# A change to a kernel

A Trainium2 kernel in raw Bass. Each change is traced through the code before it is run; then its result is given, and at the end why.

## The inputs

From the reference program:

~~~python
D_MODEL = 1024
BATCH = 1
SEQ = 512
DEPTH = 1
DEC_BATCH = 8
DEC_SEQ = 4
PAST_LEN = 4096
PAGE_SIZE = 128
H_RET = 4
DK_RET = D_MODEL // H_RET
DV_RET = 2 * DK_RET
D_RET_QK = H_RET * DK_RET
D_RET_V = H_RET * DV_RET
RET_CHUNK = 128
ROPE_BASE = 10000.0
GN_EPS = 1e-5
D_RNN = 1536
RNN_BLOCK = 128
N_RNN_BLOCKS = D_RNN // RNN_BLOCK
CONV_W = 4
LRU_C = 8.0
D_FF = -(-8 * D_MODEL // (3 * 256)) * 256
RMS_EPS = 1e-6
IN_WIDTHS = (D_RET_QK, D_RET_QK, D_RET_V, D_RET_V, D_RNN, D_RNN)
N_IN = sum(IN_WIDTHS)
SPLITS = tuple(int(s) for s in np.cumsum(IN_WIDTHS)[:-1])
kernel_name = "retnet_rglru_parallel_gated_decoder_step"
~~~

The reference program's inputs, by name, type and shape:

~~~text
x_prompt: float32 [1, 512, 1024]
x_sample: float32 [8, 4, 1024]
state_ret: float32 [1, 8, 4, 256, 512]
state_rnn_h: float32 [1, 8, 1536]
state_rnn_conv: float32 [1, 8, 3, 1536]
c_prompt: float32 [1, 1024]
c_sample: float32 [8, 1024]
w_ada: float32 [1, 1024, 6144]
b_ada: float32 [1, 6144]
norm_pre_mix: float32 [1, 1024]
norm_post_mix: float32 [1, 1024]
norm_pre_ffn: float32 [1, 1024]
norm_post_ffn: float32 [1, 1024]
w_in: float32 [1, 1024, 9216]
ret_gn_w: float32 [1, 2048]
w_br_ret: float32 [1, 2048, 1024]
conv_w: float32 [1, 4, 1536]
conv_b: float32 [1, 1536]
w_rg_a: float32 [1, 12, 128, 128]
b_rg_a: float32 [1, 1536]
w_rg_x: float32 [1, 12, 128, 128]
b_rg_x: float32 [1, 1536]
lru_param: float32 [1, 1536]
w_br_rnn: float32 [1, 1536, 1024]
w_mgate: float32 [1, 1024, 2048]
b_mgate: float32 [1, 2048]
w_out: float32 [1, 1024, 1024]
w_ffn_in: float32 [1, 1024, 5632]
w_ffn_out: float32 [1, 2816, 1024]
~~~

## The kernel

This version passes the check below. Parts that the changes do not touch are left out, as marked.

~~~python
from contextlib import ExitStack
import math
import numpy as np
import concourse.bass as bass
from concourse import mybir
ALU = mybir.AluOpType
ACT = mybir.ActivationFunctionType
F32 = mybir.dt.float32
F32R = mybir.dt.float32r
P = 128
D = 1024
KD = D // P
SEQ = 512
NB = 8
TS = 4
NS = NB * TS
T = SEQ + NS
HALF = T // 2
NSEQ = 1 + NB
PAST = 4096
H = 4
DK = 256
DV = 512
DR = 1536
# ... lines 25 to 28 left out
ET = DV // P
# ... lines 30 to 32 left out
VEC = {}
# ... lines 34 to 37 left out
    VEC[_name] = (_at, _n)
    _at += _n
NVEC = _at
CON = {}
# ... lines 42 to 47 left out
RAW = 2
STATES = 3
ADA_RING = 3
# ... lines 51 to 62 stand in the diff
    def __init__(self):
        self.slabs = []
        self.slab = {}
        self.tile = {}
        self.place = []
        self.kinds = {}
# ... lines 69 to 72 left out
        self.tile_end = {}
        self.bank = {}
        self.uses = [0] * 8
        self.pair = {}
        self.pair_uses = [0] * 4
# ... lines 78 to 85 stand in the diff
        if kind != "early":
            self.ringed.append(len(self.slabs))
        self.slabs.append((key, cols))
    def step(self, slab_key, tile_key=None):
        self.steps += 1
        if slab_key is not None:
            self.slab_end[self.slab[slab_key]] = self.steps
        if tile_key is not None:
            self.tile_end[tile_key] = self.steps
# ... lines 95 to 99 left out
        for side, key in enumerate(keys):
# ... lines 101 to 107 left out
        self.bank[key] = (b, self.uses[b])
        self.uses[b] += 1
    def use_pair(self, key, p):
        self.pair[key] = (p, self.pair_uses[p])
        self.pair_uses[p] += 1
# ... lines 113 to 116 left out
    after = {("v", 0): [], ("v", 1): ["tv0"], ("v", 2): ["tv1"], ("v", 3): ["tv2"], ("k", 0): ["tv3", "tvs"],
             ("q", 0): ["tk"]}
# ... lines 119 to 131 left out
        tiles += [("br", m) for m in range(KD)]
    return tiles + [("g", e) for e in range(ET)]
# ... lines 134 to 141 stand in the diff
    return (n - 2, n - 1) if n and n % 2 == 0 else ()
def recurrences_at(n):
# ... lines 144 to 148 left out
def make_plan():
    pl = Plan()
    ring = [0]
# ... lines 152 to 164 stand in the diff
        pl.add_tile(("br", h, m))
        pl.step(("br", h, m // 2, "w"), ("br", h, m))
# ... lines 167 to 172 left out
    def unit(h, name):
# ... lines 174 to 191 left out
        elif name[0] == "b":
            for d in range(2):
                bank(("sn", h, int(name[1]), d))
        elif name == "os":
# ... lines 196 to 204 stand in the diff
            pl.use_pair(("r", n - 1), 2)
            pl.use_pair(("i", n - 1), 3)
        pl.whole(("gr", n), 1, [KD])
# ... lines 208 to 210 left out
    pl.use_pair(("i", NR - 1), 3)
    for m in range(KD):
        pl.add_tile(("bn", m))
# ... lines 214 to 221 stand in the diff
            if name == "br":
                br_tile(h - 1, i)
# ... lines 224 to 249 left out
    for key in (("post", 0), ("pre2", 0), ("post", 1), ("pre2", 1)):
# ... lines 251 to 261 left out
    last = ("fo", KD - 1)
# ... lines 263 to 266 left out
    for i in range(len(FO_PARTS)):
        pl.step((*last, "w", i), (*last, 1))
    for half in range(2):
        bank(("post2", half))
# ... lines 271 to 278 stand in the diff
        return w["w_gb"][key[1]]
    if kind == "bn":
        return w["w_brnn"][key[1], key[3]]
    if kind in "qkvg":
# ... lines 283 to 289 left out
    if kind in ("fg", "fu"):
# ... lines 291 to 293 left out
def hybrid_layer_kernel(nc, w, out):
    pl = make_plan()
    def val(table, key):
        at, n = table[key]
        return slice(at, at + n)
    with ExitStack() as top:
        def sem(name):
            return top.enter_context(nc.semaphore(name))
        def sb(ctx, name, shape, dt=F32):
            return ctx.enter_context(nc.sbuf_tensor(name, shape, dt))
        ps = top.enter_context(nc.psum_tensor("ps", [P, 8, 512], F32))
        h_hi = sb(top, "h_hi", [P, KD, T], F32R)
        h_lo = sb(top, "h_lo", [P, KD, T], F32R)
        raw = sb(top, "raw", [P, RAW, COLS])
        w_hi = sb(top, "w_hi", [P, RING, COLS], F32R)
        w_lo = sb(top, "w_lo", [P, RING, COLS], F32R)
# ... lines 310 to 316 stand in the diff
        eps_rms = sb(top, "eps_rms", [P, 1])
# ... lines 318 to 337 stand in the diff
        y_hi = sb(rnn, "y_hi", [P, NR, T], F32R)
        y_lo = sb(rnn, "y_lo", [P, NR, T], F32R)
        xp = sb(rnn, "xp", [P, 2, 3 + SEQ])
# ... lines 341 to 401 left out
        a_lo = sb(ffn, "a_lo", [P, NF, T], F32R)
# ... lines 403 to 409 stand in the diff
        cosin_in, dec_in, xres_in = sem("cosin_in"), sem("dec_in"), sem("xres_in")
# ... lines 411 to 415 left out
        hi_ready, lo_ready = sem("hi_ready"), sem("lo_ready")
        multiplied = sem("multiplied")
# ... lines 418 to 420 left out
        pair_full = {b: sem(f"pair_full{b}") for b in (2, 3)}
# ... lines 422 to 428 stand in the diff
        rs_ready, x_scaled = sem("rs_ready"), sem("x_scaled")
# ... lines 430 to 433 left out
        sig_c, lru_e = sem("sig_c"), sem("lru_e")
# ... lines 435 to 445 left out
        def vcol(name, i, n=1):
            a = VEC[name][0] + i
            return vec[:, a:a + n]
        def ccol(name, i=0, n=None, rows=P):
            a, k = CON[name]
            n = k if n is None else n
            return con[0:rows, a + i:a + i + n]
# ... lines 453 to 466 left out
        def parts_of(i):
            kind, n = pl.place[i]
            if kind == "early":
                return early_hi[:, n, :], early_lo[:, n, :], None
            r = pl.ringed.index(i)
            return w_hi[:, r % RING, :], w_lo[:, r % RING, :], pl.ringed[r - RING] if r >= RING else None
        def samples(ap):
            return ap[:, SEQ:T].rearrange("p (b t) -> p b t", t=TS)
        def wait_tile(eng, key):
            eng.wait_ge(multiplied, pl.tile_end[key])
        def took(key):
            return taken[pl.tile[key] % 2], pl.tile[key] // 2 + 1
        def wait_took(eng, key):
            eng.wait_ge(*took(key))
        def wait_full(eng, key):
            b, u = pl.bank[key]
            eng.wait_ge(bank_full[b], u + 1)
# ... lines 484 to 486 left out
        def wait_freed(eng, key):
            eng.wait_ge(*freed(key))
        def wait_pair(eng, key):
            p, u = pl.pair[key]
            eng.wait_ge(pair_full[p], u + 1)
        def pair_freed(key):
            p, u = pl.pair[key]
            return pair_free[p], u + 1
        def states_stored(eng):
            for i in range(STATES):
                eng.wait_ge(s_stored[i], 16 * len(range(i, H * NB, STATES)))
            for i in range(2):
                eng.wait_ge(f_stored[i], 16 * H)
# ... lines 500 to 503 left out
        def raw_slab(i):
# ... lines 505 to 520 stand in the diff
        def rnn_memory_free(eng):
# ... lines 522 to 528 stand in the diff
            def done(self, ins, signal=None, value=None, wait=True):
                signal = self.step if signal is None else signal
# ... lines 531 to 533 left out
                if wait:
                    self.eng.wait_ge(signal, value)
# ... lines 536 to 542 stand in the diff
                    key, cols = pl.slabs[i]
                    place, loaded, _, last = raw_slab(i)
                    if last is not None:
                        sp.wait_ge(lo_ready, last + 1)
                    sp.dma_start(place[:, 0:cols], slab_source(w, key)).then_inc(loaded, 16)
                    nxt[0] += 1
            def load_x(i):
                sp.dma_start(x_in[:, 2 * i:2 * i + 2, :], w["x"][:, 2 * i:2 * i + 2, :]).then_inc(x_loaded[i], 16)
            sp.dma_start(con[:], w["con"]).then_inc(con_in, 16)
            load_x(0)
# ... lines 553 to 567 stand in the diff
            load_to(pl.slab[("v", 0, 1, "w", 0)])
            rnn_memory_free(sp)
            sp.dma_start(cosin[:], w["cosin"]).then_inc(cosin_in, 16)
            for h in range(H):
                load_to(pl.slab[("k", h, 0, "w", 0)])
                if h:
                    wait_freed(sp, ("sc", h - 1, JT - 1))
                sp.dma_start(dec[:], w["dec"][h]).then_inc(dec_in, 16)
            load_to(pl.slab[("wo", KD - 2 * EARLY, "w", 0)])
            sp.wait_ge(mix_ready, KD)
            states_stored(sp)
            sp.dma_start(xr_[:], w["x"]).then_inc(xres_in, 16)
            load_to(len(pl.slabs) - 1)
            for half in range(2):
                for k in range(KD):
                    sp.wait_ge(y_done, KD * half + k + 1)
                    sp.dma_start(out["y"][:, k, cols_of(half)], xr_[:, k, cols_of(half)]).then_inc(stored, 16)
            sp.wait_ge(stored, 16 * (1 + 2 * KD))
        @block.tensor
        def _(pe):
# ... lines 588 to 605 left out
            def project(key, parts, hi, lo, ready=None, base=0, after=None, before_last=None, before_tile=None):
                claim(key)
                k, total = 0, sum(parts)
                for i, n in enumerate(parts):
                    s = pl.slab[(*key, "w", i)]
                    pe.wait_ge(lo_ready, s + 1)
# ... lines 612 to 619 left out
                    mm.then_inc(multiplied, 1)
# ... lines 621 to 624 left out
            def take_bank(key):
# ... lines 626 to 628 left out
                return ps[:, b, :], bank_full[b]
            def take_pair(key):
                p, u = pl.pair[key]
# ... lines 632 to 666 stand in the diff
                    take_bank(("pre2", half))
                dst, full = ps[:, pl.bank[("pre2", half)][0], :], bank_full[pl.bank[("pre2", half)][0]]
                for k in ks:
                    pe.wait_ge(xsq_ready, KD * half + k + 1)
                    mm = nc.tensor.matmul(dst[:, 0:HALF], ccol("ones"), x1_sq[:, k, :], start=k == 0, stop=k == KD - 1)
                if k == KD - 1:
                    mm.then_inc(full, 1)
            def total_half(name, half, value):
                pe.wait_ge(norm_summed, value)
                dst, full = take_bank((name, half))
                nc.tensor.matmul(dst[:, 0:HALF], ccol("ones"), rsn[:, cols_of(half)], start=True,
                                 stop=True).then_inc(full, 1)
            pe.wait_ge(con_in, 16)
            for k in range(KD):
                pe.wait_ge(sq_ready, k + 1)
                for half in range(2):
                    mm = nc.tensor.matmul(ps[:, 6 + half, 0:HALF], ccol("ones"),
                                          sq_in[:, k, half * HALF:(half + 1) * HALF],
# ... lines 685 to 698 stand in the diff
                pe.wait_ge(xc_ready, n + 1)
                for g, name in enumerate(("r", "i")):
                    dst, full = take_pair((name, n))
                    for half in range(2):
# ... lines 703 to 715 stand in the diff
                if n == NR - 1:
                    recurrent_gates(n)
                for m in GATE_TILES.get(n, ()):
# ... lines 719 to 731 stand in the diff
                s = pl.slab[("br", h, m // 2, "w")]
                pe.wait_ge(lo_ready, s + 1)
# ... lines 734 to 738 left out
                mm.then_inc(multiplied, 1)
            def total(keys, src, ready, value):
                pe.wait_ge(ready, value)
                for half, key in enumerate(keys):
                    dst, full = take_bank(key)
                    nc.tensor.matmul(dst[:, 0:HALF], ccol("ones"), src[:, half * HALF:(half + 1) * HALF],
                                     start=True, stop=True).then_inc(full, 1)
# ... lines 746 to 749 left out
            def turn_v(h, e):
                wait_took(pe, ("v", h, e))
                dst, full = take_bank(("tv", h, e))
                for j in range(JT):
                    mm = nc.tensor.transpose(dst[:, j * P:(j + 1) * P], vf[:, e % 2, j * P:(j + 1) * P], ccol("ident"))
                mm.then_inc(full, 1)
            def turn_samples(key, src, n):
                dst, full = take_bank(key)
                for d in range(n):
                    mm = nc.tensor.transpose(dst[0:3 * NS, d * P:(d + 1) * P], src[:, d, :], ccol("ident"))
                mm.then_inc(full, 1)
            def turn_k(h):
                pe.wait_ge(k_ready, h + 1)
                for half in range(2):
                    dst, full = take_bank(("tk", h, half))
# ... lines 765 to 769 left out
                    mm.then_inc(full, 1)
                pe.wait_ge(k3_ready, h + 1)
                turn_samples(("tks", h), k3, 2)
            def score(h):
                pe.wait_ge(q_ready, h + 1)
                for j in range(JT):
                    dst, full = take_bank(("sc", h, j))
# ... lines 777 to 780 left out
                dst, full = take_bank(("scs", h))
# ... lines 782 to 785 left out
            def outputs(h, tiles):
# ... lines 787 to 790 left out
                for o in tiles:
                    dst, full = take_bank(("o", h, o))
                    for j in range(JT):
                        mm = nc.tensor.matmul(dst[:, j * P:SEQ], v_tok[:, j, o * P:(o + 1) * P],
                                              scores(j), start=j == 0, stop=j == JT - 1,
                                              skip_group_check=True)
                    mm.then_inc(full, 1)
            def final_state(h):
                for half in range(2):
                    wait_freed(pe, ("tk", h, half))
                for d in range(2):
                    dst, full = take_bank(("fs", h, d))
# ... lines 803 to 806 left out
            def sample(h, b):
# ... lines 808 to 814 left out
                at = 2 * NS * b
                for d in range(2):
# ... lines 817 to 819 left out
                    mm = nc.tensor.matmul(ps[0:NS, 7, :], q_st[:, d, at:at + NS], s_lo[:, e], start=False, stop=False,
                                          skip_group_check=True)
# ... lines 822 to 825 left out
                for d in range(2):
                    dst, full = take_bank(("sn", h, b, d))
# ... lines 828 to 830 left out
            def within_samples(h):
                wait_freed(pe, ("scs", h))
                wait_freed(pe, ("tvs", h))
                nc.tensor.matmul(ps[0:NS, 7, :], pms[:, :], v_raw[0:NS, :], start=False, stop=True,
                                 skip_group_check=True).then_inc(bank_full[7], 1)
            def turn_outputs(h):
                wait_freed(pe, ("os7", h))
                dst, full = take_bank(("os", h))
# ... lines 839 to 922 left out
            last = ("fo", KD - 1)
# ... lines 924 to 939 left out
        def _(act):
            own = Own(act, act_step)
            do = own.done
            nxt = [0]
            A = nc.scalar.activation
            def split_to(s):
                while nxt[0] <= s and nxt[0] < len(pl.slabs):
                    i = nxt[0]
                    cols = pl.slabs[i][1]
                    src, loaded, value, _ = raw_slab(i)
                    act.wait_ge(loaded, value)
                    hi, _, last = parts_of(i)
                    if last is not None:
                        act.wait_ge(multiplied, pl.slab_end[last])
                    A(hi[:, 0:cols], src[:, 0:cols], ACT.Copy).then_inc(hi_ready, 1)
                    nxt[0] += 1
            def ahead(key, part=0):
                split_to(pl.slab[(*key, "w", part)] + AHEAD)
            def evacuate(key, dst, func=ACT.Copy, **kw):
                wait_tile(act, key)
                do(A(halves(dst), out_tile(key), func, **kw), *took(key), wait=False)
            def hi_of_first(part):
                act.wait_ge(samples_ready, part + 1)
                for k in range(part * KD // 2, (part + 1) * KD // 2):
                    if k % 2:
                        x = x_in[:, k, 0:SEQ]
                        do(A(x, x, ACT.Identity, scale=scale1[:, k, 0:1], bias=mod[:, k, 0:1]))
                    else:
                        act.wait_ge(modulated, k // 2 + 1)
                    do(A(h_hi[:, k, :], x_in[:, k, :], ACT.Copy), h_hi_ready, wait=False)
# ... lines 970 to 974 left out
            def square_input(i):
                act.wait_ge(x_loaded[i], 16)
                for k in (2 * i, 2 * i + 1):
# ... lines 978 to 1002 stand in the diff
                    act.wait_ge(ix_ready, n - 1)
# ... lines 1004 to 1012 left out
                do(A(u, rr[:, n % 2, :], ACT.Tanh, scale=c4[:, n:n + 1]), u_ready)
            def roots(tiles):
                for n in tiles:
# ... lines 1016 to 1028 stand in the diff
                if n >= 2:
                    act.wait_ge(xc_ready, n - 1)
# ... lines 1031 to 1033 left out
                wait_tile(act, ("xr", n))
                t = out_tile(("xr", n))
                do(A(halves(xc[:, n % 2, :]), t, ACT.Identity, scale=vcol("conv_w", 4 * n + 3), bias=vcol("conv_b", n)),
                   wait=False)
                do(A(xp[:, n % 2, 3:3 + HALF], t[:, 0, :], ACT.Copy), wait=False)
                do(A(xp[:, n % 2, 3 + HALF:3 + SEQ], t[:, 1, 0:SEQ - HALF], ACT.Copy), wait=False)
                do(A(xs[:, n % 2, :, 3:3 + TS], t[:, 1, SEQ - HALF:HALF].rearrange("p (b t) -> p b t", t=TS),
                     ACT.Copy), *took(("xr", n)), wait=False)
# ... lines 1042 to 1047 left out
                wait_tile(act, ("gr", n))
                do(A(halves(gelu[:, n % 3, :]), out_tile(("gr", n)), ACT.Gelu_apprx_tanh), *took(("gr", n)), wait=False)
# ... lines 1050 to 1052 left out
                for m in GATE_TILES.get(n, ()):
                    ahead(("gb", m))
# ... lines 1055 to 1061 stand in the diff
                wait_full(act, ("scs", h))
                act.wait_ge(qc_ready, h + 1)
                for k in range(ET):
                    do(A(square_of(k), oo[:, k, :], ACT.Square), o_squared, wait=False)
            def turned(key, dst, src, **kw):
                wait_full(act, key)
                do(A(dst, src, ACT.Copy, **kw), *freed(key), wait=False)
# ... lines 1069 to 1087 left out
            def unit(h, name):
# ... lines 1089 to 1095 left out
                elif name == "tk":
# ... lines 1097 to 1099 left out
                    for half in range(2):
                        wait_full(act, ("tk", h, half))
                        do(A(k_tok[:, 2 * half, :], spare(("tk", h, half))[:, 0:DK], ACT.Copy,
                             scale=ccol("kdec", 2 * half * H + h, 1)), wait=False)
# ... lines 1104 to 1241 left out
        def _(dve):
# ... lines 1243 to 1245 left out
            nxt = [0]
            def split_to(s):
                while nxt[0] <= s and nxt[0] < len(pl.slabs):
                    i = nxt[0]
                    cols = pl.slabs[i][1]
                    dve.wait_ge(hi_ready, i + 1)
                    hi, lo, _ = parts_of(i)
                    V.tensor_tensor(lo[:, 0:cols], raw_slab(i)[0][:, 0:cols], hi[:, 0:cols].bitcast(F32),
                                    ALU.subtract).then_inc(lo_ready, 1)
                    nxt[0] += 1
# ... lines 1256 to 1262 left out
            def for_samples(vals):
                return vals[:, :, 1:NSEQ].unsqueeze(3).to_broadcast([P, KD, NB, TS])
# ... lines 1265 to 1305 stand in the diff
                for vals, op in ((scale1, ALU.mult), (shift1, ALU.add)):
                    v = vals[:, ks, 1:NSEQ].unsqueeze(3).to_broadcast([P, KD // 2, NB, TS])
                    do(V.tensor_tensor(x, x, v, op), *((samples_ready, part + 1) if vals is shift1 else (None, None)))
                for k in range(ks.start, ks.stop + 1):
                    if k < ks.stop and k % 2 == 0:
                        x = x_in[:, k, 0:SEQ]
                        do(V.tensor_scalar(x, x, scale1[:, k, 0:1], shift1[:, k, 0:1], ALU.mult, ALU.add), modulated,
                           wait=False)
# ... lines 1314 to 1320 stand in the diff
                dve.wait_ge(hist_ready, n + 1)
                c, cs = xc[:, n % 2, 0:SEQ], samples(xc[:, n % 2, :])
# ... lines 1323 to 1337 left out
            def recur(n):
# ... lines 1339 to 1347 left out
                    dve.wait_ge(last_saved, n)
                do(V.tensor_tensor_scan(hs[:], u, bb[:], 0.0, ALU.mult, ALU.add), scanned)
# ... lines 1350 to 1358 stand in the diff
                ahead(("gr", n))
                for i in recurrences_at(n):
# ... lines 1361 to 1368 left out
            for m in range(KD):
                split_to(pl.slab[("bn", m, "w", 1)] + AHEAD)
                wait_took(dve, ("gb", m))
                wait_tile(dve, ("bn", m))
# ... lines 1373 to 1382 stand in the diff
            def rope(name, h, i):
                dst, signal = (q_r, q_ready) if name == "q" else (k_r, k_ready)
# ... lines 1385 to 1390 left out
                else:
                    do(V.tensor_tensor(halves(rot[:, 0, :]), x, sin, ALU.mult), wait=False)
                    do(V.tensor_tensor(halves(rot[:, 1, :]), x, cos, ALU.mult), *took((name, h, 1)))
                    do(V.tensor_tensor(dst[:, 0, :], dst[:, 0, :], rot[:, 0, :], ALU.subtract), wait=False)
# ... lines 1395 to 1416 left out
            def add_tiles(h):
                wait_full(dve, ("os", h))
                parts = ps[:, pl.bank[("os", h)][0], 0:ET * 2 * NS].rearrange("p (e c) -> p e c", e=ET)
# ... lines 1420 to 1571 left out
            def second_input(half):
                at = prompt_of(half)
# ... lines 1574 to 1634 left out
            first = len(items)
# ... lines 1636 to 1653 left out
        def _(pool):
# ... lines 1655 to 1676 left out
            def last(n):
# ... lines 1678 to 1709 left out
            for h in range(H):
# ... lines 1711 to 1722 left out
                for b in range(NB):
                    u = h * NB + b
                    if STATES <= u + 1 < H * NB:
                        last = u + 1 - STATES
# ... lines 1727 to 1741 left out
def constants():
    con = np.zeros((P, NCON), np.float32)
    def put(name, rows, a):
        at, n = CON[name]
# ... lines 1746 to 1750 left out
    ks = DK ** -0.5
# ... lines 1752 to 1766 left out
    kk, mm = w.shape
    return w.reshape(kk // P, P, mm // P, P).transpose(2, 1, 0, 3).reshape(mm // P, P, kk)
def kernel(**inputs):
# ... lines 1770 to 1772 left out
    at = {}
# ... lines 1774 to 1778 left out
    parts = {
# ... lines 1780 to 1794 left out
    q, k, v, g, xr, gr = (weight_tiles(win[:, a:b]) for a, b in zip(cuts[:-1], cuts[1:]))
# ... lines 1796 to 1800 left out
    at["w_brnn"] = weight_tiles(x["w_br_rnn"][0]).reshape(KD, P, 2, 6 * P).transpose(0, 2, 1, 3)
    at["w_bret"] = x["w_br_ret"][0].reshape(H, ET, P, 4, 2, P).transpose(0, 3, 2, 1, 4, 5).reshape(H, 4, P, ET * 2 * P)
# ... lines 1803 to 1810 stand in the diff
    nc = bacc.Bacc("TRN2", target_bir_lowering=False, num_devices=1, dynamic_dma_scratch_size=8192)
    arrays, ins, dst = {}, {}, {}
# ... lines 1813 to 1816 left out
    for name, shape in outs.items():
        dst[name] = nc.dram_tensor(f"out_{name}", shape, F32, kind="ExternalOutput").ap()
# ... lines 1819 to 1821 left out
    rnn = r["out_rnn"]
    last = rnn[:, :, 0:9].transpose(2, 1, 0).reshape(NSEQ, DR)
# ... lines 1824 to 1827 left out
~~~

## The check

Each version is built for the chip and then run in the instruction-level simulator with its race detector on. The run must end, and the outputs must be finite and agree with the reference within bounds. A version can fail by a data race, a semaphore race, a deadlock, NaN or inf, wrong values, a read of memory that it has not written, or a refusal by the build. The simulator fills memory that was never written with NaN and refuses most reads of bytes that still belong to an earlier tile.

## Change 1, to the kernel above

~~~diff
--- before.py
+++ after.py
@@ -51,12 +51,11 @@
 RING = 3
 AHEAD = 2
 COLS = 1024
-ADA_CHUNK = 512
-ADA_CHUNKS = 6 * D // ADA_CHUNK
-ADA_PARTS = 4
-ADA_START = 4
-FIRST = (0, 2, 1, 3)
-FIRST_SPLIT = (0, 2)
+ADA_BLOCKS = 6
+FIRST_BLOCKS = 2
+GROUPS = 4
+ADA_COLS = COLS // GROUPS
+ROWS = 32
 def gamma(h):
     return float(np.float32(1.0) - np.float32(2.0) ** np.float32(-5.0 - h))
 class Plan:
@@ -78,8 +77,6 @@
     def add_slab(self, key, cols):
         self.slab[key] = len(self.slabs)
         kind = "early" if key[0] in ("fg", "fu") and key[1] < EARLY else "raw"
-        if key[0] == "ad":
-            kind = "first" if key[1] < ADA_START else "ada"
         mine = self.kinds.setdefault(kind, [])
         self.place.append((kind, len(mine)))
         mine.append(len(self.slabs))
@@ -134,8 +131,8 @@
 GATE_TILES = {1: (0,), 4: (1,), 7: (2,), 10: (3,), NR - 1: (4, 5, 6, 7)}
 BN_PARTS = (NR // 2, NR // 2)
 def later_slabs(m, part):
-    first = ADA_PARTS * (ADA_START + m) + 2 * part
-    return first, first + 1
+    first = 4 * m + 2 * part
+    return [(FIRST_BLOCKS + j // KD, j % KD) for j in (first, first + 1)]
 def roots_at(n):
     if n == NR - 1 or n == NR:
         return (n - 1,)
@@ -152,13 +149,9 @@
     def bank(key):
         pl.use_bank(key, 4 + ring[0] % 3)
         ring[0] += 1
-    def chunk_slab(j):
-        c, i = divmod(j, ADA_PARTS)
-        pl.add_slab(("ad", c, "w", i), 2 * ADA_CHUNK)
-        pl.step(("ad", c, "w", i), ("ad", c))
-        if i == 0 and c >= ADA_START:
-            pl.use_pair(("ad", c), 2)
-            pl.use_pair(("adt", c), 3)
+    def block(b):
+        pl.use_pair(("ad", b), 2)
+        pl.use_pair(("adt", b), 3)
     def br_tile(h, m):
         if m % 2 == 0:
             pl.add_slab(("br", h, m // 2, "w"), ET * 2 * P)
@@ -196,9 +189,6 @@
             bank(("os", h))
         elif name == "mean":
             mean(h - 1)
-    for c in FIRST:
-        for i in FIRST_SPLIT:
-            chunk_slab(ADA_PARTS * c + i)
     for n in range(NR):
         pl.whole(("xr", n), 1, [KD])
         if n:
@@ -214,8 +204,9 @@
         for i, n in enumerate(BN_PARTS):
             pl.add_slab(("bn", m, "w", i), n * P)
             pl.step(("bn", m, "w", i), ("bn", m))
-            for j in later_slabs(m, i):
-                chunk_slab(j)
+            for b, k in later_slabs(m, i):
+                if k == 0:
+                    block(b)
     for h in range(H):
         after = retention_units(h)
         for name, i in head_tiles(h):
@@ -271,8 +262,6 @@
     return pl
 def slab_source(w, key):
     kind = key[0]
-    if kind == "ad":
-        return w["w_ada"][key[1], key[3]]
     if kind in ("xr", "gr"):
         return w["w_rnn"][key[1], 0 if kind == "xr" else 1]
     if kind == "gb":
@@ -310,7 +299,6 @@
         vec = sb(top, "vec", [P, NVEC])
         con = sb(top, "con", [P, NCON])
         mod = sb(top, "mod", [P, 48, NSEQ])
-        scale1 = sb(top, "scale1", [P, KD, NSEQ])
         scale2 = sb(top, "scale2", [P, KD, NSEQ])
         gate1 = sb(top, "gate1", [P, KD, NSEQ])
         gate2 = sb(top, "gate2", [P, KD, NSEQ])
@@ -318,20 +306,21 @@
         eps_gn = sb(top, "eps_gn", [P, 1])
         c4 = sb(top, "c4", [P, NR])
         c2n = sb(top, "c2n", [P, NR])
-        csil = sb(top, "csil", [P, KD, NSEQ])
-        c_st = sb(top, "c_st", [P, KD, 2 * NSEQ], F32R)
+        c_rows = sb(top, "c_rows", [P, KD, ROWS])
+        csil = c_rows[:, :, 0:NSEQ]
         start = ExitStack()
         x_in = sb(start, "x_in", [P, KD, T])
+        scale1 = sb(start, "scale1", [P, KD, NSEQ])
         sq_in = sb(start, "sq_in", [P, KD, T])
         rs_in = sb(start, "rs_in", [P, T])
         tiny = sb(start, "tiny", [P, 6, 16])
-        ada_raw = sb(start, "ada_raw", [P, ADA_START * ADA_PARTS, COLS])
-        ada_row0 = sb(start, "ada_row0", [2 * NSEQ, 2, ADA_CHUNK])
+        ada_raw = sb(start, "ada_raw", [P, FIRST_BLOCKS * KD, COLS])
+        ada_row0 = sb(start, "ada_row0", [P, FIRST_BLOCKS, ADA_COLS])
         start.close()
         gbr_scope = ExitStack()
         gbr = sb(gbr_scope, "gbr", [P, KD, T])
         rnn = ExitStack()
-        ada_row = sb(rnn, "ada_row", [2 * NSEQ, 2, ADA_CHUNK])
+        ada_row = sb(rnn, "ada_row", [P, ADA_COLS])
         ada_late = sb(rnn, "ada_late", [P, ADA_RING, COLS])
         rnn_out = sb(rnn, "rnn_out", [P, NR, 36])
         rg_w = sb(rnn, "rg_w", [P, NR, 2, P])
@@ -403,7 +392,7 @@
         ffn.close()
         vec_in, con_in, rg_in = sem("vec_in"), sem("con_in"), sem("rg_in")
         x_loaded = [sem(f"x_loaded{i}") for i in range(4)]
-        ada_in = [sem(f"ada_in{i}") for i in range(ADA_START * ADA_PARTS)]
+        ada_in = [sem(f"ada_in{i}") for i in range(FIRST_BLOCKS * KD)]
         late_in = [sem(f"late_in{i}") for i in range(ADA_RING)]
         raw_in = [sem(f"raw_in{i}") for i in range(RAW)]
         early_in = [sem(f"early_in{i}") for i in range(2 * EARLY)]
@@ -422,7 +411,7 @@
         pair_free = {b: sem(f"pair_free{b}") for b in (2, 3)}
         dve_step, act_step, pool_step = sem("dve_step"), sem("act_step"), sem("pool_step")
         row_ready, turned0, cond_ready = sem("row_ready"), sem("turned0"), sem("cond_ready")
-        chunk_done = sem("chunk_done")
+        block_done, late_used, rows_clear = sem("block_done"), sem("late_used"), sem("rows_clear")
         sq_ready, sq_used, sq_added, std_ready = (sem(n) for n in ("sq_ready", "sq_used", "sq_added", "std_ready"))
         o_summed, o_squared, sq_summed, norm_summed = (sem(n) for n in ("o_summed", "o_squared", "sq_summed",
                                                                         "norm_summed"))
@@ -505,16 +494,7 @@
             kind, n = pl.place[i]
             if kind == "early":
                 return early_raw0[:, n, :] if n < 4 else early_raw1[:, n - 4, :], early_in[n], 16, None
-            if kind == "raw":
-                return (raw[:, n % RAW, :], raw_in[n % RAW], 16 * (n // RAW + 1),
-                        pl.kinds[kind][n - RAW] if n >= RAW else None)
-            if kind == "first":
-                n = first_place(pl.slabs[i][0][1], pl.slabs[i][0][3])
-                return ada_raw[:, n, :], ada_in[n], 16, None
-            return (ada_late[:, n % ADA_RING, :], late_in[n % ADA_RING], 16 * (n // ADA_RING + 1),
-                    pl.kinds[kind][n - ADA_RING] if n >= ADA_RING else None)
-        def first_place(c, i):
-            return ADA_PARTS * FIRST.index(c) + i
+            return raw[:, n % RAW, :], raw_in[n % RAW], 16 * (n // RAW + 1), pl.kinds[kind][n - RAW] if n >= RAW else None
         def scores(j):
             at = sum(SEQ - i * P for i in range(j))
             return pm[:, at:at + SEQ - j * P]
@@ -522,7 +502,7 @@
             for m in (KD - 2, KD - 1):
                 wait_took(eng, ("bn", m))
             eng.wait_ge(stored, 16)
-            wait_pair(eng, ("adt", ADA_CHUNKS - 1))
+            wait_pair(eng, ("adt", ADA_BLOCKS - 1))
         class Own:
             def __init__(self, eng, step):
                 self.eng, self.step, self.count = eng, step, {}
@@ -536,7 +516,16 @@
         block = top.enter_context(nc.Block())
         @block.sync
         def _(sp):
-            nxt = [len(pl.kinds["first"])]
+            nxt = [0]
+            late = [0]
+            def load_late(n):
+                while late[0] < n:
+                    j = late[0]
+                    if j >= ADA_RING:
+                        sp.wait_ge(late_used, j - ADA_RING + 1)
+                    sp.dma_start(ada_late[:, j % ADA_RING, :], w["w_ada"][FIRST_BLOCKS + j // KD, j % KD])\
+                        .then_inc(late_in[j % ADA_RING], 16)
+                    late[0] += 1
             def load_to(s):
                 while nxt[0] <= s and nxt[0] < len(pl.slabs):
                     i = nxt[0]
@@ -553,15 +542,18 @@
             sp.dma_start(vec[:], w["vec"]).then_inc(vec_in, 16)
             for i in range(1, 4):
                 load_x(i)
-            for c in FIRST:
-                for i in range(ADA_PARTS):
-                    n = first_place(c, i)
-                    sp.dma_start(ada_raw[:, n, :], w["w_ada"][c, i]).then_inc(ada_in[n], 16)
-            load_to(pl.slab[("gr", 0, "w", 0)])
+            for n in range(FIRST_BLOCKS * KD):
+                if n == KD:
+                    load_to(pl.slab[("gr", 0, "w", 0)])
+                sp.dma_start(ada_raw[:, n, :], w["w_ada"][n // KD, n % KD]).then_inc(ada_in[n], 16)
             sp.wait_ge(h_ready, KD)
             sp.wait_ge(c4_ready, 1)
             sp.dma_start(rg_w[:], w["w_rg"]).then_inc(rg_in, 16)
-            load_to(pl.slab[("bn", KD - 1, "w", 1)])
+            load_to(pl.slab[("bn", 0, "w", 0)])
+            for m in range(KD):
+                for part in range(2):
+                    load_to(pl.slab[("bn", m, "w", part)])
+                    load_late(4 * m + 2 * part + 2)
             sp.wait_ge(last_saved, NR)
             sp.wait_ge(tails_saved, NR)
             sp.dma_start(out["rnn"], rnn_out[:]).then_inc(stored, 16)
@@ -632,35 +624,15 @@
                 if u:
                     pe.wait_ge(pair_free[p], u)
                 return ps[:, 2 * p:2 * p + 2, :], pair_full[p]
-            def modulation(q):
-                c, i = divmod(q, ADA_PARTS)
-                dst = ps[:, c if c < ADA_START else 4, :]
-                if c < ADA_START and i not in FIRST_SPLIT:
-                    n = first_place(c, i)
-                    pe.wait_ge(ada_in[n], 16)
-                    for j in range(2):
-                        mm = nc.tensor.matmul(dst[0:NSEQ, :], csil[:, 2 * i + j, :],
-                                              ada_raw[:, n, j * ADA_CHUNK:(j + 1) * ADA_CHUNK], start=False,
-                                              stop=i == ADA_PARTS - 1 and j == 1, skip_group_check=True)
-                    if i == ADA_PARTS - 1:
-                        mm.then_inc(chunk_done, 1)
-                    return
-                if c >= ADA_START and i == 0:
-                    take_pair(("ad", c))
-                s = pl.slab[("ad", c, "w", i)]
-                pe.wait_ge(lo_ready, s + 1)
-                for j in range(2):
-                    for p, part in enumerate(parts_of(s)[0:2]):
-                        mm = nc.tensor.matmul(dst[0:2 * NSEQ, :], c_st[:, 2 * i + j, :],
-                                              part[:, j * ADA_CHUNK:(j + 1) * ADA_CHUNK],
-                                              start=i == 0 and j == 0 and p == 0,
-                                              stop=i == ADA_PARTS - 1 and j == 1 and p == 1,
-                                              skip_group_check=True)
-                mm.then_inc(multiplied, 1)
+            def modulation(bank, k, slab, last):
+                for g in range(GROUPS):
+                    mm = nc.tensor.matmul(ps[g * ROWS:(g + 1) * ROWS, bank, 0:ADA_COLS], c_rows[:, k, :],
+                                          slab[:, g * ADA_COLS:(g + 1) * ADA_COLS], start=k == 0, stop=k == KD - 1,
+                                          skip_group_check=True)
+                mm.then_inc(last, 1)
             def ada_turn(rows, dst, signal):
-                for j in range(ADA_CHUNK // P):
-                    mm = nc.tensor.transpose(dst[:, 2 * j * NSEQ:2 * (j + 1) * NSEQ], rows[:, j * P:(j + 1) * P],
-                                             ccol("ident", 0, 2 * NSEQ, 2 * NSEQ))
+                for j in range(ADA_COLS // P):
+                    mm = nc.tensor.transpose(dst[:, j * P:(j + 1) * P], rows[:, j * P:(j + 1) * P], ccol("ident"))
                 mm.then_inc(signal, 1)
             def add_squares(half, ks):
                 if ks[0] == 0:
@@ -685,14 +657,15 @@
                                           start=k == 0, stop=k == KD - 1)
             mm.then_inc(sq_used, 1)
             pe.wait_ge(cond_ready, 1)
-            def turn_first(n):
-                pe.wait_ge(row_ready, n + 1)
-                ada_turn(ada_row0[:, n % 2, :], ps[:, 4 + n // 2, 8 * NSEQ * (n % 2):], turned0)
-            for n, c in enumerate(FIRST):
-                for i in range(ADA_PARTS):
-                    modulation(ADA_PARTS * c + i)
-                if n:
-                    turn_first(n - 1)
+            def turn_first(b):
+                pe.wait_ge(row_ready, b + 1)
+                ada_turn(ada_row0[:, b, :], ps[:, 4 + b, :], turned0)
+            for b in range(FIRST_BLOCKS):
+                for k in range(KD):
+                    pe.wait_ge(ada_in[b * KD + k], 16)
+                    modulation(2 + b, k, ada_raw[:, b * KD + k, :], block_done)
+                    if b and k == 2:
+                        turn_first(0)
             def recurrent_gates(n):
                 if n == 0:
                     pe.wait_ge(rg_in, 16)
@@ -703,13 +676,13 @@
                         mm = nc.tensor.matmul(dst[:, half, 0:HALF], rg_w[:, n, g, :],
                                               xc[:, n % 2, half * HALF:(half + 1) * HALF], start=True, stop=True)
                     mm.then_inc(full, 1)
-            def turn_later(c):
-                pe.wait_ge(*pair_freed(("ad", c)))
-                dst, full = take_pair(("adt", c))
-                ada_turn(ada_row[:, c % 2, :], dst[:, 0, :], full)
+            def turn_later(b):
+                pe.wait_ge(*pair_freed(("ad", b)))
+                dst, full = take_pair(("adt", b))
+                ada_turn(ada_row, dst[:, 0, :], full)
             for n in range(NR):
                 project(("xr", n), [KD], h_hi, h_lo, h_ready if n == 0 else None, 0,
-                        before_tile=None if n else {KD // 2: lambda: turn_first(ADA_START - 1)})
+                        before_tile=None if n else {KD // 2: lambda: turn_first(1)})
                 if n:
                     recurrent_gates(n - 1)
                 project(("gr", n), [KD], h_hi, h_lo)
@@ -719,13 +692,17 @@
                     project(("gb", m), [KD], h_hi, h_lo)
             for m in range(KD):
                 def modulate(part, m=m):
-                    for q in later_slabs(m, part):
-                        modulation(q)
-                c = ADA_START + m - 1
+                    for j, (b, k) in enumerate(later_slabs(m, part)):
+                        n = 4 * m + 2 * part + j
+                        if k == 0:
+                            take_pair(("ad", b))
+                        pe.wait_ge(late_in[n % ADA_RING], 16 * (n // ADA_RING + 1))
+                        modulation(4, k, ada_late[:, n % ADA_RING, :], late_used)
+                b = FIRST_BLOCKS + m // 2 - 1
                 project(("bn", m), BN_PARTS, y_hi, y_lo, y_ready if m == 0 else None, 0,
                         after=[lambda: modulate(0), lambda: modulate(1)],
-                        before_last=(lambda c=c: turn_later(c)) if m else None)
-            turn_later(ADA_CHUNKS - 1)
+                        before_last=(lambda b=b: turn_later(b)) if m and m % 2 == 0 else None)
+            turn_later(ADA_BLOCKS - 1)
             def branch(h, m):
                 if m == 0:
                     pe.wait_ge(r_ready, ET * (h + 1))
@@ -978,25 +955,21 @@
                     do(A(sq_in[:, k, :], x_in[:, k, :], ACT.Square), sq_ready, wait=False)
             square_input(0)
             act.wait_ge(vec_in, 16)
-            do(A(csil[:], vec[:, val(VEC, "c")].rearrange("p (k c) -> p k c", k=KD), ACT.Sigmoid), sig_c, wait=False)
+            act.wait_ge(rows_clear, 1)
+            do(A(csil, vec[:, val(VEC, "c")].rearrange("p (k c) -> p k c", k=KD), ACT.Sigmoid), sig_c, wait=False)
             do(A(tiny[:, 0, 0:NR], vec[:, val(VEC, "lru")], ACT.Abs))
             do(A(tiny[:, 1, 0:NR], tiny[:, 0, 0:NR], ACT.Exp, scale=-1.0), lru_e, wait=False)
             for i in range(1, 4):
                 square_input(i)
-            split_to(RING - 1)
             act.wait_ge(sq_used, 1)
             act.wait_ge(eps_ready, 1)
             do(A(halves(rs_in[:]), ps[:, 6:8, 0:HALF], ACT.Sqrt, bias=eps_rms[:, 0:1], scale=1.0 / D), std_ready,
                wait=False)
-            for n, c in enumerate(FIRST):
-                split_to(pl.slab[("ad", c, "w", FIRST_SPLIT[-1])] + AHEAD)
-                act.wait_ge(chunk_done, n + 1)
-                if n >= 2:
-                    act.wait_ge(turned0, n - 1)
-                do(A(ada_row0[:, n % 2, :], ps[0:2 * NSEQ, c, :], ACT.Copy), row_ready, wait=False)
-                if n == 2:
-                    hi_of_first(0)
-            hi_of_first(1)
+            for b in range(FIRST_BLOCKS):
+                act.wait_ge(block_done, KD * (b + 1))
+                do(A(ada_row0[:, b, :], ps[:, 2 + b, 0:ADA_COLS], ACT.Copy), row_ready, wait=False)
+                split_to(pl.slab[("gr", 0, "w", 0)])
+                hi_of_first(b)
             def gates(n):
                 if n >= 2:
                     act.wait_ge(scanned, n - 1)
@@ -1016,13 +989,11 @@
                     do(A(ee[:, n % 2, :], rr[:, n % 2, :], ACT.Exp, scale=c2n[:, n:n + 1]), e_ready, wait=False)
                 for n in tiles:
                     do(A(su[:, n % 2, :], uu[:, n % 2, :], ACT.Sqrt), su_ready, wait=False)
-            def modulation_rows(m):
-                c = ADA_START + m
-                split_to(pl.slab[("ad", c, "w", ADA_PARTS - 1)] + AHEAD)
-                act.wait_ge(multiplied, pl.tile_end[("ad", c)])
-                if m >= 2:
-                    wait_pair(act, ("adt", c - 2))
-                do(A(ada_row[:, c % 2, :], ps[0:2 * NSEQ, 4, :], ACT.Copy), *pair_freed(("ad", c)), wait=False)
+            def modulation_rows(b):
+                act.wait_ge(late_used, KD * (b - FIRST_BLOCKS + 1))
+                if b > FIRST_BLOCKS:
+                    wait_pair(act, ("adt", b - 1))
+                do(A(ada_row[:, :], ps[:, 4, 0:ADA_COLS], ACT.Copy), *pair_freed(("ad", b)), wait=False)
             act.wait_ge(h_ready, KD)
             for n in range(NR):
                 ahead(("xr", n))
@@ -1055,7 +1026,8 @@
                     evacuate(("gb", m), gbr[:, m, :], ACT.Sigmoid, bias=vcol("b_gb", m))
             for m in range(KD):
                 split_to(pl.slab[("bn", m, "w", 1)] + AHEAD)
-                modulation_rows(m)
+                if m % 2:
+                    modulation_rows(FIRST_BLOCKS + m // 2)
             def gn_squares(h):
                 for half in range(2):
                     wait_freed(act, ("mu", h, half))
@@ -1265,41 +1237,36 @@
             def lo_of_input(first, x, k):
                 dve.wait_ge(h_hi_ready, first + k + 1)
                 do(V.tensor_tensor(h_lo[:, k, :], x, h_hi[:, k, :].bitcast(F32), ALU.subtract), h_ready)
+            do(V.memset(c_rows[:], 0.0), rows_clear)
             do(V.memset(eps_rms[:], RMS_EPS))
             do(V.memset(eps_gn[:], GN_EPS), eps_ready)
             dve.wait_ge(sig_c, 1)
-            do(V.tensor_tensor(csil[:], csil[:], vec[:, val(VEC, "c")].rearrange("p (k c) -> p k c", k=KD), ALU.mult))
-            do(V.tensor_copy(c_st[:, :, 0:NSEQ], csil[:]))
-            do(V.tensor_tensor(c_st[:, :, NSEQ:2 * NSEQ], csil[:], c_st[:, :, 0:NSEQ].bitcast(F32), ALU.subtract),
+            do(V.tensor_tensor(csil, csil, vec[:, val(VEC, "c")].rearrange("p (k c) -> p k c", k=KD), ALU.mult),
                cond_ready)
             dve.wait_ge(lru_e, 1)
             e, z = (tiny[:, i, 0:NR] for i in (1, 2))
             do(V.tensor_scalar(z, e, 2.0, None, ALU.add))
             do(V.reciprocal(z, z))
             do(V.tensor_tensor(z, z, e, ALU.mult), z_ready)
-            split_to(pl.slab[("ad", FIRST[1], "w", FIRST_SPLIT[-1])])
             dve.wait_ge(std_ready, 1)
             do(V.reciprocal(rs_in[:], rs_in[:]))
             for k in range(KD):
-                if k == KD // 2:
-                    split_to(pl.slab[("ad", FIRST[2], "w", FIRST_SPLIT[-1])])
                 do(V.tensor_tensor(x_in[:, k, :], x_in[:, k, :], rs_in[:], ALU.mult), wait=False)
-            split_to(pl.slab[("ad", FIRST[3], "w", FIRST_SPLIT[-1])])
-            def add_bias(c, n, src):
-                t = ADA_CHUNK // P
-                bias = vcol("b_ada", t * c, t * n).unsqueeze(2).to_broadcast([P, t * n, NSEQ])
-                dst = mod[:, t * c:t * (c + n), :]
-                parts = src[:, 0:2 * t * n * NSEQ].rearrange("p (t c) -> p t c", c=2 * NSEQ)
-                do(V.tensor_tensor(dst, parts[:, :, 0:NSEQ], bias, ALU.add))
-                return V.tensor_tensor(dst, dst, parts[:, :, NSEQ:2 * NSEQ], ALU.add)
+            def add_bias(tile, src, g, n):
+                per = ADA_COLS // P
+                bias = vcol("b_ada", tile, per * n).rearrange("p (g j) -> p g j", j=per)
+                parts = src[:, 0:ADA_COLS].rearrange("p (j g c) -> p g j c", j=per, c=ROWS)
+                dst = mod[:, tile:tile + per * n, :].rearrange("p (g j) c -> p g j c", j=per)
+                return V.tensor_tensor(dst, parts[:, g:g + n, :, 0:NSEQ],
+                                       bias.unsqueeze(3).to_broadcast([P, n, per, NSEQ]), ALU.add)
             def channels(name):
                 return vcol(name, 0, KD).unsqueeze(2).to_broadcast([P, KD, NSEQ])
             shift1 = mod[:, 0:KD, :]
             def first_input(part):
                 ks = slice(part * KD // 2, (part + 1) * KD // 2)
-                dve.wait_ge(turned0, 2 * part + 2)
+                dve.wait_ge(turned0, part + 1)
                 for n in (0, 1):
-                    do(add_bias(FIRST[2 * part + n], 1, ps[:, 4 + part, 8 * NSEQ * n:]))
+                    do(add_bias(KD * n + ks.start, ps[:, 4 + part, :], 2 * n, 2))
                 do(V.scalar_tensor_tensor(scale1[:, ks, :], mod[:, KD + ks.start:KD + ks.stop, :], 1.0,
                                           channels("n_pre")[:, ks, :], ALU.add, ALU.mult))
                 x = x_in[:, ks, SEQ:T].rearrange("p k (b t) -> p k b t", t=TS)
@@ -1314,7 +1281,7 @@
                     if k > ks.start:
                         lo_of_input(0, x_in[:, k - 1, :], k - 1)
             first_input(0)
-            split_to(pl.slab[("xr", 0, "w", 0)])
+            split_to(pl.slab[("gr", 0, "w", 0)])
             first_input(1)
             def conv(n):
                 wait_took(dve, ("xr", n))
@@ -1350,9 +1317,9 @@
                 wait_took(dve, ("gr", n))
                 do(V.tensor_tensor(bb[:], hs[:], gelu[:, n % 3, :], ALU.mult))
                 split_x(y_hi[:, n, :], y_lo[:, n, :], bb[:], y_ready)
-            def ada_out(c):
-                wait_pair(dve, ("adt", c))
-                do(add_bias(c, 1, ps[:, 6, :]), *pair_freed(("adt", c)))
+            def ada_out(b):
+                wait_pair(dve, ("adt", b))
+                do(add_bias(KD * b, ps[:, 6, :], 0, GROUPS), *pair_freed(("adt", b)))
             for n in range(NR):
                 ahead(("xr", n))
                 conv(n)
@@ -1373,10 +1340,9 @@
                 t, c = took(("bn", m))
                 do(V.tensor_tensor(halves(gbr[:, m, :]), halves(gbr[:, m, :]), out_tile(("bn", m)), ALU.mult), t, c,
                    wait=False)
-                if m:
-                    ada_out(ADA_START + m - 1)
-                split_to(pl.slab[("ad", ADA_START + m, "w", ADA_PARTS - 1)] + AHEAD)
-            ada_out(ADA_CHUNKS - 1)
+                if m and m % 2 == 0:
+                    ada_out(FIRST_BLOCKS + m // 2 - 1)
+            ada_out(ADA_BLOCKS - 1)
             do(V.tensor_tensor(gate1[:], mod[:, 2 * KD:3 * KD, :], channels("n_post"), ALU.mult))
             do(V.scalar_tensor_tensor(scale2[:], mod[:, 4 * KD:5 * KD, :], 1.0, channels("n_pre2"), ALU.add, ALU.mult))
             do(V.tensor_tensor(gate2[:], mod[:, 5 * KD:6 * KD, :], channels("n_post2"), ALU.mult))
@@ -1803,8 +1769,9 @@
     at["w_out"] = weight_tiles(x["w_out"][0])
     at["w_fin"] = np.stack([weight_tiles(x["w_ffn_in"][0][:, :FF]), weight_tiles(x["w_ffn_in"][0][:, FF:])], axis=1)
     at["w_fo"] = weight_tiles(x["w_ffn_out"][0])
-    at["w_ada"] = x["w_ada"][0].reshape(ADA_PARTS, 2, P, ADA_CHUNKS, ADA_CHUNK).transpose(3, 0, 2, 1, 4).reshape(
-        ADA_CHUNKS, ADA_PARTS, P, 2 * ADA_CHUNK)
+    ada = x["w_ada"][0].reshape(KD, P, 2 * FIRST_BLOCKS + 2 * (ADA_BLOCKS - FIRST_BLOCKS), 2 * ADA_COLS)
+    order = [0, 2, 1, 3] + list(range(4, ada.shape[2]))
+    at["w_ada"] = ada[:, :, order, :].reshape(KD, P, ADA_BLOCKS, COLS).transpose(2, 0, 1, 3)
     at["w_rg"] = np.stack([x["w_rg_a"][0], x["w_rg_x"][0]], axis=1).transpose(2, 0, 1, 3)
     at["state"] = x["state_ret"][0]
     outs = {"y": (P, KD, T), "rnn": (P, NR, 36), "rp": (H, DK, DV), "rs": (NB, H, DK, DV)}
~~~

### Trace

1. Hunks in order.
- Constants: 12 chunks of 512 columns become 6 blocks of 1024, each in 4 groups of 256.
- Plan: the `ad` slabs leave it, and `block(b)` takes pairs 2 and 3.
- SBUF: `c_rows` replaces `csil`/`c_st`, `scale1` moves to `start`, and `ada_row0`, `ada_row` and `ada_raw` change shape.
- Semaphores: `block_done`, `late_used`, `rows_clear` replace `chunk_done`.
- SP: `load_late`, and a new order of first loads.
- PE: `modulation` into banks 2, 3, 4; turns into 4, 5, 6.
- ACT: row copies and splits. DVE: memset, `add_bias`, `first_input`, `ada_out`.
- Host: `w_ada` layout.

2. Space. Top scope: `csil` 288 + `c_st` 576 + `scale1` 288 = 1152 bytes leave, and `c_rows` brings 8·32·4 = 1024. Start scope: `ada_raw` keeps 16 slabs, `ada_row0` falls from 4096 to 2048, `scale1` adds 288. `ada_row` falls from 4096 to 1024. Each scope shrinks.

3. Are the unused rows of `c_rows` defined? `do(V.memset(c_rows[:], 0.0), rows_clear)` precedes ACT's `act.wait_ge(rows_clear, 1)` and the Sigmoid into columns 0:9. DVE waits `sig_c`, multiplies, and signals `cond_ready`, for which PE waits. Columns 9:32 are zero, and `vec` has landed before ACT's signal. Closed.

4. Matmul shapes. `ps[g * ROWS:(g + 1) * ROWS, bank, 0:ADA_COLS]` starts at partitions 0, 32, 64, 96 with M=32, N=256, K=128. The Trainium skill's TensorE page gives 0/32/64/96 as legal output starts. Does `start=k == 0` in group 1 erase group 0? The PSUM page clears bits over bank × written quadrants only, and each group fills exactly one quadrant. At k=0 four quadrants are opened, k=1..7 accumulate. All 128 rows are written, so ACT's `ps[:, 2 + b, 0:ADA_COLS]` reads no unwritten bytes.

5. Values. Host: 1024 input rows are split (KD, P), and 12 chunks of 512 are ordered 0,2,1,3,4..11. Block 0 holds chunks 0 and 2, block 1 holds 1 and 3. The final shape is (6, 8, 128, 1024), matching `w["w_ada"][n // KD, n % KD]`. The transpose puts block column 256g+128j+p at partition p, column 128j+32g+c, which is `"p (j g c)"`. `first_input(0)`: n=0 writes tiles 0..3 from groups 0,1 (chunk 0), n=1 writes 8..11 from groups 2,3 (chunk 2). Part 1 writes 4..7 and 12..15 from chunks 1 and 3. Later block b writes tiles 8b..8b+7 with tile 8b+2g+j, also right for the bias. Free dims are (g, j, c), three at most; the only PSUM operand is `parts`. Values agree.

6. First phase ordering. PE increments `block_done` once per k; ACT waits 8, then 16. ACT copies row 0 (`row_ready` 1); PE at b=1, k=2 runs `turn_first(0)` into bank 4, `turned0` 1. DVE's `first_input(0)` waits 1 and part 1 waits 2. Can ACT stall between? After row 0 it splits `xr`0 and `gr`0, both loaded before slab n=8 with no slot wait (RAW=2), then `hi_of_first(0)` waits on DVE, which needs only PE's turn. Then ACT copies row 1, and `project` calls `turn_first(1)` at tile 4, whose earlier tiles need only the first half. No cycle.

7. Bank conflicts early. Does `xr`0 or `gr`0 meet a block's bank? PE is in order, and `turn_first(1)` waits `row_ready` 2, so both ACT copies are finished before `gr`0 is issued; `xr`0's first half can run while ACT copies bank 3. If tiles use banks 0–1 and 2–3 alternately, as pair numbering suggests (`out_tile` is left out), that is another bank. Banks 4 and 5 are read by DVE before `conv(0)`, and `recurrent_gates(0)` waits `xc_ready`. Nothing overlaps.

8. Start memory reused by `ada_late` and `ada_row`. SP waits `h_ready` KD and `c4_ready`. `h_ready` 8 follows every `h_hi` copy, hence each read of `scale1`, `x_in`, and, through `turned0` 2 and `block_done` 16, each read of `ada_row0` and `ada_raw`. ACT waits `h_ready` KD too. Ordered.

9. `load_late` by hand. After `bn`0 part 0: j=0,1. After part 1: j=2, then j=3 waits `late_used` 1, given by `modulate(0)` of `bn`0. Middle, m=3 part 0: j=12 waits 10, j=13 waits 11; slab 10 is consumed in `bn`2 part 1, already loaded. Last: j=31 waits 29, slab 28 in `bn`7 part 0. PE needs slabs 4m+2part and the next only after the matching `bn` slab, and SP issues them just after that load. `late_in` values 16·(n//3+1) have one DMA outstanding per slot.

10. Could split-ahead close a cycle? DVE at m=2 splits through `bn`3 part 1; SP reaches it after j=13 (`late_used` 11), from `bn`2 part 1. PE there needs `turn_later(2)`: ACT's `modulation_rows(2)` ran at m=1 on `late_used` 8. `take_pair(("ad", 3))` at m=2 waits that same ACT free. `turn_later(3)` at m=4 needs `ada_out(2)`, issued by DVE at the end of m=2. At m=6 `turn_later(4)` needs `ada_out(3)` from m=4, and the final one needs `ada_out(4)` from m=6. At m=7 the two-ahead slab's SP load stands behind `last_saved`/`tails_saved`, which concern the recurrence finished earlier. No cycle.

11. Single `ada_row`: `modulation_rows(b)` waits `wait_pair(adt, b-1)`, so the transposes have read it. Bank 4 is refilled only after `pair_freed(ad, b)`. `ada_out` reads bank 6, freed before the next turn. Counts: the plan adds four uses to pairs 2 and 3, matching four frees. `multiplied` loses the `ad` increments on both sides.

12. After `ada_out(5)`, does the head's bank ring reach bank 6 too soon? DVE has split only two slabs past `bn`7 by then, and `lo_ready` of later `v` slabs follows `ada_out(5)` in DVE order; bank 6 is third in the ring, after `v` 3. Ordered.

13. Forecast: no fault is found. The riskiest access is `ada_late` and the lone `ada_row` being reused during the `bn` tiles, closed by `late_used` and by `wait_pair(act, ("adt", b - 1))`. Remaining doubt lies in left-out lines of `project` and `done`.

Verdict before the run: it passes the check (chance of passing: 86 in 100).

### Result

The version passed the check. It also gave the right result on a Trainium2 chip.

## Why change 1 passed

A near version deadlocked:

~~~text
DeadlockException: Deadlock detected!
simulate(): machine quiescent with 56 timeline(s) still parked — deadlock:
  core 0 I-11452: parked on SemWait { wait: SyncWait { sync_type: semaphore, id: 126, ant_name: Some("raw_in0"), wait_mode: sem_ge_imm, wait_value: Some(32), wait_reg: None }, receive_overhead_ns: 8 }
  core 0 I-13089: parked on SemWait { wait: SyncWait { sync_type: semaphore, id: 149, ant_name: Some("hi_ready"), wait_mode: sem_ge_imm, wait_value: Some(3), wait_reg: None }, receive_overhead_ns: 7 }
[cut]
~~~

From that version to this one:

~~~diff
--- before.py
+++ after.py
@@ -544,6 +544,7 @@
                 load_x(i)
             for n in range(FIRST_BLOCKS * KD):
+                if n == KD:
+                    load_to(pl.slab[("gr", 0, "w", 0)])
                 sp.dma_start(ada_raw[:, n, :], w["w_ada"][n // KD, n % KD]).then_inc(ada_in[n], 16)
-            load_to(pl.slab[("gr", 0, "w", 0)])
             sp.wait_ge(h_ready, KD)
             sp.wait_ge(c4_ready, 1)
@@ -961,5 +962,4 @@
             for i in range(1, 4):
                 square_input(i)
-            split_to(RING - 1)
             act.wait_ge(sq_used, 1)
             act.wait_ge(eps_ready, 1)
@@ -969,4 +969,5 @@
                 act.wait_ge(block_done, KD * (b + 1))
                 do(A(ada_row0[:, b, :], ps[:, 2 + b, 0:ADA_COLS], ACT.Copy), row_ready, wait=False)
+                split_to(pl.slab[("gr", 0, "w", 0)])
                 hi_of_first(b)
             def gates(n):
@@ -1248,5 +1249,4 @@
             do(V.reciprocal(z, z))
             do(V.tensor_tensor(z, z, e, ALU.mult), z_ready)
-            split_to(RING - 1)
             dve.wait_ge(std_ready, 1)
             do(V.reciprocal(rs_in[:], rs_in[:]))
@@ -1282,4 +1282,5 @@
                         lo_of_input(0, x_in[:, k - 1, :], k - 1)
             first_input(0)
+            split_to(pl.slab[("gr", 0, "w", 0)])
             first_input(1)
             def conv(n):
~~~

The place most easily broken is the start-up splitting of weight slabs. The change drops the `ad` slabs from the plan, so slab 0 is `xr` 0, slab 1 `gr` 0 and slab 2 `xr` 1.

The near version kept `split_to(RING - 1)`, which covers slabs 0, 1 and 2, on ACT ahead of the `sq_used` wait and on DVE ahead of `std_ready`. With `RAW = 2`, slab 2 is the second load of raw slot 0, so ACT waits for `raw_in0` at 32. DVE waits for `hi_ready` at 3. SP's `load_to(pl.slab[("gr", 0, "w", 0)])` stops at slab 1, and slab 2 is issued only after `sp.wait_ge(h_ready, KD)`. `h_ready` needs ACT's `hi_of_first` and DVE's `first_input`, which come after those splits: a cycle. The message prints both values; that the timelines are ACT and DVE is likely.

The old kernel had the same call safely on ACT (its DVE split to an `ad` slab there instead): slabs 0 to 2 were `ad` slabs of kind "first", loaded before `h_ready`.

Now both engines split only to `gr` 0 at start-up; the loads of `xr` 0 and `gr` 0 wait for no slot to be freed. DVE's call stands between `first_input(0)` and `first_input(1)`, so PE gets `lo_ready` for `xr` 0 and reaches `turn_first(1)`, for which `first_input(1)` waits. The rule comes from the code. Hunk 1's move alone breaks no cycle, since those DMAs wait on nothing.

The trace in hindsight. The forecast was right. Step 6 came closest: it saw that ACT splits only `xr` 0 and `gr` 0, with no slot wait. It left out that slab 2 is loaded behind `h_ready`, and that DVE's split must precede `first_input(1)`.

Step 6 is false in "which needs only PE's turn": in `first_input(0)` DVE also waits for `h_hi_ready` from ACT in `lo_of_input` before it modulates k = 2. That exchange still has no cycle.

Step 1 is false in saying that `ada_raw` changes shape: 4 · 4 and 2 · 8 slabs are both 16, as step 2 says, and only the expression changes.

The counts in steps 2, 4, 5, 9 and 10 recount correctly. Step 7 rests on the left-out `out_tile`, and step 12 on the left-out lines of `unit` that call `bank` for the turns of `v` (the ring itself, `4 + ring[0] % 3` from `ring = [0]`, is printed, and its third bank is 6). The simulator pass shows no conflict in its run; the separate chip run gave right results.

To carry over. When a change removes slabs from the front of a shared load plan, recount what each fixed index such as `RING - 1` now names, and check that the loader issues that slab before any wait that depends on the engines splitting it.
